# A change to a kernel

A Trainium2 kernel in Tile for eight cores. Each change is traced through the code before it is run; then its result is given, and at the end why.

## The inputs

From the reference program:

~~~python
D_MODEL = 1024
BATCH = 1
SEQ = 512
DEPTH = 2
GRID_W = 64
CTX_LEN = 256
HEAD_DIM = 64
MIX_HALF = D_MODEL // 2
N_MOD = 9
D_FF = ((8 * D_MODEL // 3 + 127) // 128) * 128
EPS = 1e-6
ROPE_THETA = 10000.0
NEG = -1e30
N_EVEN = (DEPTH + 1) // 2
N_ODD = DEPTH // 2
A_HEADS = MIX_HALF // HEAD_DIM
A_KV_HEADS = A_HEADS // 4
WINDOW = 128
A_BLOCK = 128
A_W = A_HEADS * HEAD_DIM
A_KV = A_KV_HEADS * HEAD_DIM
B_GROUPS = MIX_HALF // HEAD_DIM
B_CHUNK = 128
B_W = B_GROUPS * HEAD_DIM
EVEN_SPLIT = [A_W, A_W + A_KV, A_W + 2 * A_KV, A_W + 2 * A_KV + B_W]
EVEN_IN = A_W + 2 * A_KV + 2 * B_W
EVEN_MIX = A_W + B_W
POOL_WINDOWS = (2, 4, 8, 16)
C_GROUPS = len(POOL_WINDOWS)
C_W = MIX_HALF
C_GROUP_W = C_W // C_GROUPS
D_HEADS = MIX_HALF // HEAD_DIM
D_W = D_HEADS * HEAD_DIM
NA_ROWS = 8
NA_COLS = 16
ODD_SPLIT = [C_W, C_W + D_W, C_W + 2 * D_W]
ODD_IN = C_W + 3 * D_W
ODD_MIX = C_W + D_W
kernel_name = 'hybrid_dit_prefix_trunk'
_drawn_inputs = setup_float32
def setup_float32(seed: int = 0) -> dict:
    key = jax.random.key(0)
    ks = jax.random.split(key, 24)
    f32 = jnp.float32
    def nrm(k, shape, sd):
        return jax.random.normal(k, shape, f32) * sd
    d = D_MODEL
    return {
        'x': nrm(ks[0], (BATCH, SEQ, d), 1.0),
        'c': nrm(ks[1], (BATCH, d), 1.0),
        'ctx': nrm(ks[2], (BATCH, CTX_LEN, d), 1.0),
        'c_ctx': nrm(ks[3], (d,), 1.0),
        'ada_w': nrm(ks[4], (DEPTH, d, N_MOD * d), 0.5 * d ** -0.5),
        'ada_b': nrm(ks[5], (DEPTH, N_MOD * d), 0.02),
        'norm_g': 1.0 + nrm(ks[6], (DEPTH, 3, d), 0.05),
        'ffn_w_gu': nrm(ks[7], (DEPTH, 2, d, 2 * D_FF), d ** -0.5),
        'ffn_w_down': nrm(ks[8], (DEPTH, 2, D_FF, d), D_FF ** -0.5),
        'ev_w_in': nrm(ks[9], (N_EVEN, d, EVEN_IN), d ** -0.5),
        'ev_w_out': nrm(ks[10], (N_EVEN, EVEN_MIX, d), EVEN_MIX ** -0.5),
        'a_q_gain': 1.0 + nrm(ks[11], (N_EVEN, HEAD_DIM), 0.05),
        'a_k_gain': 1.0 + nrm(ks[12], (N_EVEN, HEAD_DIM), 0.05),
        'a_sink': nrm(ks[13], (N_EVEN, A_HEADS), 0.5),
        'b_v_gain': 1.0 + nrm(ks[14], (N_EVEN, B_W), 0.05),
        'b_ws': nrm(ks[15], (N_EVEN, B_GROUPS, B_CHUNK, B_CHUNK), B_CHUNK ** -0.5),
        'b_bias': 1.0 + nrm(ks[16], (N_EVEN, B_GROUPS, B_CHUNK), 0.1),
        'od_w_in': nrm(ks[17], (N_ODD, d, ODD_IN), d ** -0.5),
        'od_w_out': nrm(ks[18], (N_ODD, ODD_MIX, d), ODD_MIX ** -0.5),
        'c_w_pool': nrm(ks[19], (N_ODD, C_GROUPS, C_GROUP_W, C_GROUP_W), C_GROUP_W ** -0.5),
        'c_scale': 1.0 + nrm(ks[20], (N_ODD, C_W), 0.1),
        'd_q_gain': 1.0 + nrm(ks[21], (N_ODD, HEAD_DIM), 0.05),
        'd_k_gain': 1.0 + nrm(ks[22], (N_ODD, HEAD_DIM), 0.05),
        'd_rpb': nrm(ks[23], (N_ODD, D_HEADS, 2 * NA_ROWS - 1, 2 * NA_COLS - 1), 0.5),
    }
def setup_float32(seed=0):
    import zlib
    import numpy as np
    out = dict(_drawn_inputs(seed))
    spreads = {}
    factors = {'ctx': 3.138,
     'a_q_gain': 8.0,
     'a_k_gain': 8.0,
     'a_sink': 8.0,
     'b_v_gain': 8.0,
     'b_bias': 3.708,
     'c_scale': 3.056,
     'd_q_gain': 8.0,
     'd_k_gain': 8.0,
     'd_rpb': 8.0}
    for name, (base, spread) in spreads.items():
        noise = np.random.default_rng([zlib.crc32(name.encode()), seed]).standard_normal(out[name].shape)
        drawn = base * np.exp(spread * noise) if base else spread * noise
        out[name] = jnp.asarray(drawn.astype(out[name].dtype))
    for name, factor in factors.items():
        out[name] = (out[name] * factor).astype(out[name].dtype)
    return out
def setup_inputs():
    return {k: jnp.asarray(v).astype(jnp.bfloat16) for k, v in setup_float32(0).items()}
~~~

## The kernel

This version passes the check below. Parts that the changes do not touch are left out, as marked.

~~~python
import numpy as np
import ml_dtypes
from concourse import mybir
import concourse.bass as bass
from concourse.masks import make_identity
BF = mybir.dt.bfloat16
F32 = mybir.dt.float32
I32 = mybir.dt.int32
AF = mybir.ActivationFunctionType
OP = mybir.AluOpType
AX = mybir.AxisListType
ALL = ("core_a", "core_b", "hbm")
GROUPS = [list(range(8))]
EPS = 1e-6
# ... lines 15 to 26 left out
def _rope_tables():
# ... lines 28 to 33 left out
    sinv = np.concatenate([-np.sin(ar), np.sin(ar), -np.sin(ac), np.sin(ac)], 1)
    both = np.stack([cosv, sinv], 1).reshape(4, 128, 2, 64).transpose(1, 2, 0, 3)
    return np.ascontiguousarray(both).astype(np.float32)
def _window_masks():
    i = np.arange(128)[:, None]
    j = np.arange(128)[None, :]
    prev = np.where(j >= i, 0.0, -1e30)
    nxt = np.where(j <= i, 0.0, -1e30)
    return np.stack([prev, nxt], 1).astype(ml_dtypes.bfloat16)
def _col_mask():
    c = np.arange(64)
    qs = np.clip(c - 8, 0, 48)
# ... lines 46 to 52 stand in the diff
    for g, w in enumerate((2, 4, 8, 16)):
        lo = np.clip(t - w // 2, 0, 512)
        hi = np.clip(t + w - w // 2, 0, 512)
# ... lines 56 to 59 left out
    return np.ascontiguousarray(out).astype(ml_dtypes.bfloat16)
LN2 = float(np.log(2.0))
C_, P_, Q_ = (0, 0, 32), (1, 32, 32), (2, 64, 32)
FFN_AT = ("start", "g0", "g1", "g2", "part", "d3", "d7")
class K:
    def __init__(self, tc, ins, outs):
        self.tc, self.nc, self.ins, self.out = tc, tc.nc, ins, outs[0]
# ... lines 67 to 78 left out
    def ps(self):
        return self.psA.tile([128, 512], F32, name="ps", tag="ps")
    def big(self):
        return self.psB.tile([128, 1024], F32, name="big", tag="big")
    def load(self, out, in_):
        return self.nc.sync.dma_start(out=out, in_=in_)
    def dep(self, a, b):
        self.tc.add_manual_dep(a.ins, b.ins.name,
# ... lines 87 to 93 left out
    def rsqrt(self, src, n, tag, scale=1.0, eps=EPS):
        nc, wk = self.nc, self.wk
        V = nc.vector
        new = lambda s: wk.tile([128, n], F32, name="rq", tag=tag + s)
        v, y, t, u, w, o = [new(c) for c in "vytuwo"]
        V.tensor_scalar(v[:], src, scale, eps, OP.mult, OP.add)
        nc.scalar.activation(y[:], v[:].bitcast(I32), AF.Exp, scale=-0.5 * LN2 / 2 ** 23, bias=self.seedb[:])
        V.scalar_tensor_tensor(t[:], y[:], 1 / 0.375 ** 2, y[:], OP.mult, OP.mult)
        V.tensor_tensor(u[:], t[:], v[:], OP.mult)
# ... lines 103 to 122 stand in the diff
        nc.vector.memset(self.seedb[:], float(0.5 * LN2 * (127 - 0.043) + np.log(0.375)))
        self.ones_n = cst.tile([128, 128], BF, name="ones_n")
# ... lines 125 to 130 stand in the diff
                                pattern=[[1, 128]], channel_multiplier=1)
        th = cst.tile([16, 128], F32, name="th")
        nc.scalar.activation(th[:], cc[:], AF.Tanh, scale=0.5)
        nc.vector.tensor_scalar(th[:], th[:], 0.5, 0.5, OP.mult, OP.add)
        s2 = cst.tile([16, 128], BF, name="s2")
        nc.vector.tensor_tensor(s2[:], th[:], cc[:], OP.mult)
        pb = self.ps()[:].bitcast(BF)
        nc.tensor.transpose(pb[:, 0:16], s2[:], self.ident[0:16, 0:16])
        self.sc = cst.tile([128, 16], BF, name="sc")
        nc.vector.tensor_copy(self.sc[:], pb[:, 0:16])
    def setup_h(self):
        nc, cst = self.nc, self.cst
        pb = self.ps()[:].bitcast(BF)
# ... lines 144 to 150 stand in the diff
        nc.vector.tensor_copy(self.gT[:], pb[:, 0:48])
    def load_ada(self, l, gs):
        ins = self.ins
        for g in gs:
            w = 256 if g < 4 else 128
            t = self.wk.tile([128, 8, 256], BF, name="awt", tag="awt", bufs=5)
            c0 = 2048 * g
            for k in (0, 4):
                self.wload(t[:, k:k + 4, 0:w], ins["ada_w"][l].rearrange("(k p) f -> p k f", p=128)[:, k:k + 4, bass.ds(self.pid * w + c0, w)])
            b = self.wk.tile([1, 256], BF, name="abt", tag="abt", bufs=5)
            self.load(b[:, 0:w], ins["ada_b"][l:l + 1, bass.ds(self.pid * w + c0, w)])
            self.awt[l, g] = t
            self.ab[l, g] = b
    def mods(self, l, gs, nm):
        nc, tc = self.nc, self.tc
        n = sum(4 if g < 4 else 2 for g in gs)
        mine = self.cst.tile([128, n], F32, name="mm" + nm)
        every = self.cst.tile([128, 8, n], F32, name="me" + nm)
        with tc.collective(replica_groups=GROUPS, shared_outs=[every[:]], sems=1, stream="M") as cc:
            o = 0
            offs = {}
            p = self.ps()
            for g in gs:
                t, b = self.awt[l, g], self.ab[l, g]
                offs[g] = o
                for kk in range(2 if g < 4 else 1):
                    sl = slice(128 * kk, 128 * kk + 128)
                    for k in range(8):
                        nc.tensor.matmul(p[:, o:o + 2], t[:, k, sl], self.sc[:, k::8], start=(k == 0), stop=False)
                    nc.tensor.matmul(p[:, o:o + 2], b[:, sl], self.one2[:], start=False, stop=True)
                    o += 2
            nc.scalar.copy(mine[:], p[:, 0:n])
            i = cc.remote_dma_broadcast_einops(every[:], mine[:], remote_sem=cc.sems[0], repeat="R p f -> S p R f")
            cc.wait_inc(cc.sems[0], i, acquire=[every[:]])
        self.mod_src[nm] = (l, gs, offs, every)
    def mods_use(self, nm):
        nc = self.nc
        l, gs, offs, every = self.mod_src[nm]
        for g in gs:
            for v in ([2 * g, 2 * g + 1] if g < 4 else [8]):
                mv = self.cst.tile([128, 8, 2], F32, name="mv%s_%d" % (nm, v))
                if g < 4:
                    src = every[:, 4 * (v % 2):4 * (v % 2) + 4, offs[g]:offs[g] + 4].rearrange("p r (a s) -> p r a s", s=2)
                    dst = mv[:].rearrange("p (r a) s -> p r a s", a=2)
                else:
                    src, dst = every[:, :, offs[g]:offs[g] + 2], mv[:]
                j = v % 3
                sub = v // 3
                if j == 1:
                    nc.vector.tensor_copy(dst, src)
                    gs_ = self.gT[:, (l * 3 + sub) * 8:(l * 3 + sub) * 8 + 8].unsqueeze(2).to_broadcast([128, 8, 2])
                    nc.vector.scalar_tensor_tensor(mv[:], mv[:], 1.0, gs_, OP.add, OP.mult)
                elif j == 2 and sub != 1:
                    nc.vector.tensor_scalar(dst, src, 0.25, None, OP.mult)
                else:
                    nc.vector.tensor_copy(dst, src)
                self.E[l, v] = mv
    def mv(self, l, v, mb):
        s = 1 if mb[0] == 0 else 0
        return self.E[l, v][:, :, s:s + 1]
    def block(self, ags=(), a2as=()):
        outs = []
        self.sem = {}
        for sub, mb in ags:
            m, c0, n = mb
# ... lines 216 to 219 left out
        for mb in a2as:
            m, c0, n = mb
            for hh in range(2):
                got = self.got[m, hh] = self.xc.tile([128, 8, 4, n], BF, name="got", tag="got%d_%d" % (m, hh))
                self.send[m, hh] = self.xc.tile([128, 8, 4, n], BF, name="send", tag="send%d_%d" % (m, hh))
                self.sem["a", m, hh] = len(outs)
                outs.append(got[:])
        return self.tc.collective(replica_groups=GROUPS, shared_outs=outs, sems=len(outs), stream="S")
    def ag_send(self, cc, sub, mb):
        m, c0, n = mb
        za, z = self.za[m], self.z[m]
        sem = cc.sems[self.sem["g", m]]
        if sub != 1:
            i = cc.remote_dma_broadcast_einops(za[:].rearrange("p r k t -> p r (k t)"), z[:].rearrange("p k t -> p (k t)"),
                                               remote_sem=sem, repeat="R p f -> S p R f")
        else:
            i = 0
            for b in range(n // 16):
                i += cc.remote_dma_broadcast_einops(za[:, b].rearrange("p k (r t) -> p k r t", r=8), z[:, b],
                                                    remote_sem=sem, repeat="R p k t -> S p k R t")
        cc.wait_inc(sem, i, acquire=[za[:]])
    def a2a_send(self, cc, mb, hh):
        m, c0, n = mb
        got, send = self.got[m, hh], self.send[m, hh]
        sem = cc.sems[self.sem["a", m, hh]]
        i = cc.remote_dma_broadcast_einops(got[:].rearrange("p r k t -> p r (k t)"), send[:].rearrange("p r k t -> p r (k t)"),
                                           remote_sem=sem, rearrange="R p S f -> S p R f")
        cc.wait_inc(sem, i, acquire=[got[:]])
    def n_sq(self, mb, hh):
        m, c0, n = mb
        if hh == 0:
            self.sq[m] = self.wk.tile([128, 8, 32], BF, name="sq", tag="sq", bufs=3)
        k = slice(4 * hh, 4 * hh + 4)
        self.nc.scalar.activation(self.sq[m][:, k, :], self.h[:, k, c0:c0 + n], AF.Square)
# ... lines 254 to 260 stand in the diff
        p = self.ps()
        for k in range(8):
            nc.tensor.matmul(p[:, 0:n], self.ones_n[:], self.sq[m][:, k, :], start=(k == 0), stop=(k == 7))
        self.ssp[m] = p
    def n_rs(self, mb):
        m, c0, n = mb
        self.rs[m] = self.rsqrt(self.ssp[m][:, 0:n], 32, "n")
    def n_z(self, l, sub, mb):
        nc = self.nc
        m, c0, n = mb
        ha = self.ha[m]
        nc.vector.tensor_tensor(ha[:], ha[:], self.rs[m][:].unsqueeze(1).to_broadcast([128, 8, n]), OP.mult)
        if sub != 1:
            z = self.wk.tile([128, 8, n], BF, name="z", tag="z%d" % m, bufs=1)
            nc.vector.tensor_tensor(z[:], ha[:], self.mv(l, 3 * sub, mb).to_broadcast([128, 8, n]), OP.add)
        else:
            z = self.wk.tile([128, n // 16, 8, 16], BF, name="z", tag="z%d" % m, bufs=1)
            nc.vector.tensor_tensor(z[:].rearrange("p b k t -> p k b t"), ha[:].rearrange("p k (b t) -> p k b t", t=16),
                                    self.mv(l, 3 * sub, mb).unsqueeze(3).to_broadcast([128, 8, n // 16, 16]), OP.add)
        self.z[m] = z
    def reduce(self, mb, hh):
        nc, wk = self.nc, self.wk
        m, c0, n = mb
        w = 4 * n
        g = self.got[m, hh][:].rearrange("p r k t -> p r (k t)")
        a = wk.tile([128, 4, w], BF, name="ra", tag="ra")
        nc.vector.tensor_tensor(a[:], g[:, 0:4], g[:, 4:8], OP.add)
        b = wk.tile([128, 2, w], BF, name="rb", tag="rb")
        nc.vector.tensor_tensor(b[:], a[:, 0:2], a[:, 2:4], OP.add)
        c = wk.tile([128, 4, n], F32, name="rc", tag="rc")
# ... lines 291 to 296 stand in the diff
            if norm:
                self.n_sq(mb, hh)
    def N(self, l, sub, mb):
        self.n_ha(l, sub, mb)
        self.n_ss(mb)
        self.N2(l, sub, mb)
    def N2(self, l, sub, mb):
        self.n_rs(mb)
        self.n_z(l, sub, mb)
        self.ag_send(self.cc, sub, mb)
    def load_gu(self, l, f):
        i = 2 * l + f
        wg = self.wts.tile([128, 8, 704], BF, name="wg%d" % i, tag="wg", bufs=3)
        src = self.ins["ffn_w_gu"][l, f].rearrange("(k p) f -> p k f", p=128)
# ... lines 311 to 322 left out
    def copy_out(self, l, sub, mb, d, p, eng):
        m, c0, n = mb
        gate = self.mv(l, 3 * sub + 2, mb)[:, d, :]
        dst = self.send[m, d // 4][:, :, d % 4, :]
        if sub == 1:
            dst = dst.rearrange("p r (b t) -> p r b t", t=16)
            src = p[:, 0:8 * n].rearrange("p (b r t) -> p r b t", r=8, t=16)
        else:
            src = p[:, 0:8 * n].rearrange("p (r t) -> p r t", r=8)
# ... lines 332 to 335 left out
    def ffn(self, l, f, mb, hooks=None, ags=(), late=False):
        nc, wk = self.nc, self.wk
        m, c0, n = mb
# ... lines 339 to 341 left out
        def at(pt):
# ... lines 343 to 361 left out
        def down():
            wd = self.Wd[l, f]
            ps = {}
            def part(d, mts):
# ... lines 366 to 390 left out
    def attn_S(self, b, keys, mask, nbuf=3):
        nc, wk = self.nc, self.wk
# ... lines 393 to 396 left out
        while i < len(keys):
            kb = keys[i]
            mk = mask(b, kb)
            if mk is None and i + 1 < len(keys) and kb % 2 == 0 and keys[i + 1] == kb + 1 and mask(b, kb + 1) is None:
                nc.tensor.matmul(s[:, o:o + 256], q, self.kTm[kb // 2][:], start=True, stop=True, skip_group_check=True)
                o, i = o + 256, i + 2
                continue
            if mk is not None:
# ... lines 405 to 435 stand in the diff
    def attn_V(self, st, keys, out):
        nc = self.nc
        pT, rc = st
        o = self.ps()
        for j, kb in enumerate(keys):
            nc.tensor.matmul(o[:, 0:64], pT[:, 128 * j:128 * j + 128], self.v[kb], start=(j == 0), stop=(j == len(keys) - 1))
        nc.vector.tensor_scalar(out, o[:, 0:64], rc[:], None, OP.mult)
    def attn(self, todo):
        n = len(todo)
        st, tt = {}, {}
        for i in range(n + 2):
            if i < n:
                b, keys, mask, out = todo[i]
                st[i] = self.attn_S(b, keys, mask)
            if 0 <= i - 2 < n:
                self.attn_V(tt[i - 2], todo[i - 2][1], todo[i - 2][3])
            if 0 <= i - 1 < n:
                tt[i - 1] = self.attn_T(st[i - 1], len(todo[i - 1][1]))
            yield
    def out_proj(self, l, mb, mixT, wo):
        nc = self.nc
        for d in range(8):
            p = self.ps()
            nc.tensor.matmul(p[:, 0:256], wo[:, 128 * d:128 * d + 128], mixT[:], start=True, stop=True)
            self.copy_out(l, 1, mb, d, p, d % 2)
            if d % 4 == 3:
                self.a2a_send(self.cc, mb, d // 4)
    def rs_rows(self, src4, shape, tag, eps=EPS):
        nc, wk = self.nc, self.wk
        na = shape[2]
        sq = wk.tile([128, 2, na, 64], F32, name="sq2", tag=tag + "sq")
# ... lines 467 to 473 stand in the diff
        pb = self.ps()[:].bitcast(BF)
        for a in ((1, 0) if need_q else (1,)):
            for j in range(2):
# ... lines 477 to 486 stand in the diff
                self.qT[2 * m + j] = q[:, 128 * j:128 * j + 128]
    def load_even(self):
        nc, cst, ins, pid = self.nc, self.cst, self.ins, self.pid
        w = ins["ev_w_in"][0].rearrange("(k p) f -> p k f", p=128)
        self.wev = self.wts.tile([128, 8, 320], BF, name="wev", tag="wmix")
        kv = pid // 4
        for i, c0 in enumerate((pid * 64, kv * 64 + 512, kv * 64 + 640, pid * 64 + 768, pid * 64 + 1280)):
            self.wload(self.wev[:, :, 64 * i:64 * i + 64], w[:, :, bass.ds(c0, 64)])
        self.gb = cst.tile([128, 3, 64], BF, name="gb")
# ... lines 496 to 503 stand in the diff
        self.load(self.wsn[:], ins["b_ws"][0, 0])
        self.wmask = cst.tile([128, 2, 128], BF, name="wmask")
        self.load(self.wmask[:], nc.inline_tensor(_window_masks(), name="wmask_c")[:])
        self.rope = cst.tile([128, 2, 4, 64], F32, name="rope")
        self.wload(self.rope[:], nc.inline_tensor(_rope_tables(), name="rope_c")[:])
        self.woe = self.wts.tile([128, 1024], BF, name="woe", tag="wo", bufs=2)
        self.wload(self.woe[0:64], ins["ev_w_out"][0, bass.ds(pid * 64, 64)])
        self.wload(self.woe[64:128], ins["ev_w_out"][0, bass.ds(pid * 64 + 512, 64)])
    def setup_even(self):
        nc, cst = self.nc, self.cst
        gb, rope = self.gb, self.rope
        V = nc.vector
        self.gq = cst.tile([128, 2, 64], F32, name="gq")
        V.tensor_scalar(self.gq[:, 0], gb[:, 0], 0.125, None, OP.mult)
# ... lines 518 to 526 stand in the diff
        nc.tensor.transpose(pb[:, 0:128], self.wsn[:], self.ident[:])
        self.wsT = cst.tile([128, 128], BF, name="wsT")
        nc.scalar.mul(self.wsT[:], pb[:, 0:128], 0.5)
    def setup_rope(self):
        nc, cst, rope = self.nc, self.cst, self.rope
        V = nc.vector
# ... lines 533 to 537 left out
        for b in range(2):
            V.tensor_copy(s4[:, :, b], g4[:, :, 1 - b])
        for out, i, g in ((self.ropeC, 0, self.gq), (self.ropeS, 1, gsw)):
            V.tensor_tensor(out[:], rope[:, i].unsqueeze(2).to_broadcast([128, 4, 2, 64]),
                            g[:].unsqueeze(1).to_broadcast([128, 4, 2, 64]), OP.mult)
    def even_part(self, mb):
        nc, xc, wk = self.nc, self.xc, self.wk
        V = nc.vector
        m = mb[0]
        z = self.za[m]
        pt = self.big()
        p = pt[:].rearrange("p (j f) -> p j f", j=2)
# ... lines 550 to 555 stand in the diff
        rp = wk.tile([128, 2, 128], F32, name="rp", tag="rp")
        if m:
            x0 = 2 * m - 2
            fl = lambda t: t[:, x0:x0 + 2].rearrange("p t a d -> p t (a d)")
            V.tensor_tensor(rp[:], p[:, :, 0:128], fl(self.ropeC), OP.mult)
            t2 = wk.tile([128, 2, 128], F32, name="rt2", tag="rt2")
            g = lambda t: t.rearrange("p j (g b i) -> p j g b i", b=2, i=16)
            for b in range(2):
                V.tensor_tensor(g(t2[:])[:, :, :, b], g(p[:, :, 0:128])[:, :, :, 1 - b], g(fl(self.ropeS))[:, :, :, b], OP.mult)
        else:
            V.tensor_tensor(rp[:], p[:, :, 0:128], self.gq[:].rearrange("p a d -> p (a d)").unsqueeze(1).to_broadcast([128, 2, 128]), OP.mult)
# ... lines 567 to 573 stand in the diff
        self.v[2 * m], self.v[2 * m + 1] = v[:, 0], v[:, 1]
        if m:
            V.tensor_tensor(rp[:], rp[:], t2[:], OP.add)
        qr = wk.tile([128, 2, 2, 64], BF, name="qr", tag="qr")
        V.tensor_tensor(qr[:].rearrange("p j a d -> p (j a) d"), rp[:].rearrange("p j (a d) -> p (j a) d", a=2),
                        rs[:].unsqueeze(2).to_broadcast([128, 4, 64]), OP.mult)
        yield
        self.heads_T(mb, qr)
        yield
        x2 = wk.tile([128, 2, 2, 64], F32, name="x2", tag="x2")
        fl = lambda t: t[:].rearrange("p j a d -> p (j a d)")
        nc.scalar.activation(x2[:], uv[:], AF.Square)
        V.scalar_tensor_tensor(fl(x2), fl(x2), 1.0 / 0.044715, fl(uv), OP.add, OP.mult)
        nc.scalar.activation(x2[:], x2[:], AF.Tanh, scale=GELU_C * 0.044715)
        gl = wk.tile([128, 2, 2, 64], F32, name="gl", tag="gl")
# ... lines 589 to 595 stand in the diff
        yield
        pm = self.ps()
        nc.tensor.matmul(pm[:, 0:128], self.wsT[:], vb[:].rearrange("p t d -> p (t d)"), start=True, stop=True)
        cat = self.cat[m]
        V.scalar_tensor_tensor(cat[:, :, 1], pm[:, 0:128].rearrange("p (t d) -> p t d", t=2), self.gbias[:], gl[:, :, 0], OP.add, OP.mult)
        yield
    def even_out(self, l, mb):
        nc = self.nc
        m = mb[0]
        pb = self.ps()[:].bitcast(BF)
# ... lines 606 to 610 left out
    def even_item(self, b):
        mask = lambda b, kb: None if b < 2 or kb < 2 or kb == b else self.wmask[:, 0 if kb < b else 1]
        keys = [0, 1] if b < 2 else [0, 1] + list(range(max(2, b - 1), min(5, b + 1) + 1))
        return b, keys, mask, self.cat[b // 2][:, b % 2, 0]
    def load_odd(self):
        nc, cst, ins, pid = self.nc, self.cst, self.ins, self.pid
# ... lines 617 to 623 left out
        self.load(self.csc[:], ins["c_scale"][:].rearrange("o i -> i o"))
        self.gb2 = cst.tile([128, 2, 64], BF, name="gb2")
        self.load(self.gb2[:, 0], ins["d_q_gain"][0:1].to_broadcast([128, 64]))
        self.load(self.gb2[:, 1], ins["d_k_gain"][0:1].to_broadcast([128, 64]))
        self.pm = cst.tile([128, 4, 512], BF, name="pm")
        self.wload(self.pm[:], nc.inline_tensor(_pool_mats(), name="pool_c")[bass.ds(pid // 2, 1)].rearrange("o p t f -> (o p) t f"))
        rp = nc.dram_tensor("rpb_pad", [576], BF)
        rb = cst.tile([1, 576], BF, name="rb")
        nc.vector.memset(rb[:], 0.0)
        self.load(rb[:, 48:48 + 465], ins["d_rpb"][0].rearrange("o a b -> o (a b)"))
# ... lines 634 to 640 stand in the diff
        w = ins["od_w_in"][0].rearrange("(k p) f -> p k f", p=128)
        self.wod = self.wts.tile([128, 8, 256], BF, name="wod", tag="wmix")
        for i, c0 in enumerate((512, 0, 1024, 1536)):
            self.wload(self.wod[:, :, 64 * i:64 * i + 64], w[:, :, bass.ds(pid * 64 + c0, 64)])
    def setup_odd(self):
        nc, cst = self.nc, self.cst
        V = nc.vector
        self.gd = cst.tile([128, 2, 64], F32, name="gd")
        V.tensor_scalar(self.gd[:, 0], self.gb2[:, 0], 0.125, None, OP.mult)
        V.tensor_copy(self.gd[:, 1], self.gb2[:, 1])
        c32 = cst.tile([128, 1], F32, name="c32")
        V.tensor_copy(c32[:], self.csc[:])
        pb = self.ps()[:].bitcast(BF)
# ... lines 654 to 664 stand in the diff
            nc.scalar.copy(self.woo[64:128, 512 * hh:512 * hh + 512], p[64:128, :])
    def odd_part(self, mb):
        nc, xc, wk = self.nc, self.xc, self.wk
        V = nc.vector
        m = mb[0]
        z = self.za[m]
        pt = self.big()
        p = pt[:].rearrange("p (j f) -> p j f", j=2)
        c0 = 0 if m else 128
# ... lines 674 to 679 stand in the diff
        sq = wk.tile([128, 2, 2, 64], F32, name="sq2", tag="qsq")
        nc.scalar.activation(sq[:, :, 0:na], src, AF.Square)
        rp = wk.tile([128, 2, 2, 64], F32, name="rp", tag="rp")
        V.tensor_tensor(rp[:, :, a0:], src, self.gd[:, a0:].unsqueeze(1).to_broadcast([128, 2, na, 64]), OP.mult)
        ss = wk.tile([128, 2, 2], F32, name="ss2", tag="qss")
# ... lines 685 to 691 stand in the diff
        if m:
            xp = xc.tile([128, 2, 64], BF, name="xp", tag="xp%d" % m)
            nc.scalar.copy(xp[:], p[:, :, 64:128])
            self.xp[2 * m], self.xp[2 * m + 1] = xp[:, 0], xp[:, 1]
        qr = wk.tile([128, 2, 2, 64], BF, name="qr", tag="qr")
        V.tensor_tensor(qr[:, :, a0:], rp[:, :, a0:],
                        rs[:].rearrange("p (j a) -> p j a", a=2)[:, :, a0:].unsqueeze(3).to_broadcast([128, 2, na, 64]), OP.mult)
        yield
        self.heads_T(mb, qr, need_q=m != 0)
        yield
# ... lines 702 to 709 left out
    def odd_out(self, l, mb):
        nc = self.nc
        i = mb[0] - 1
        pb = self.ps()[:].bitcast(BF)
# ... lines 714 to 717 left out
    def gather_out(self, mb, cc, oe, sem):
        nc = self.nc
        m, c0, n = mb
        hb = self.xc.tile([128, 8, 32], BF, name="hb", tag="hb%d" % m)
        nc.scalar.copy(hb[:], self.h[:, :, c0:c0 + n])
        pb = self.ps()[:].bitcast(BF)
# ... lines 724 to 728 left out
        i = cc.remote_dma_broadcast_einops(oe[:], om[:], remote_sem=sem, repeat="R p f -> S p R f")
        cc.wait_inc(sem, i, acquire=[oe[:]])
# ... lines 731 to 738 left out
    def body(self):
        nc, cst, tc = self.nc, self.cst, self.tc
        self.E, self.Wg, self.Wd, self.awt, self.ab, self.mod_src = {}, {}, {}, {}, {}, {}
        self.wq, self.pace = [], 3
        self.ssp, self.sq, self.rs, self.ha, self.z, self.za = {}, {}, {}, {}, {}, {}
        self.got, self.send, self.qT, self.kT, self.kTm, self.v, self.xp, self.cat, self.mixT = {}, {}, {}, {}, {}, {}, {}, {}, {}
        C, P, Q = C_, P_, Q_
        self.setup()
# ... lines 747 to 767 stand in the diff
        self.load_down(0, 1)
        self.load_ada(1, [0, 1, 2, 3, 4])
        self.load_odd()
        self.load_gu(1, 0)
        self.load_down(1, 0)
        self.load_od_in()
# ... lines 774 to 791 stand in the diff
                for k, v in o.items():
                    out.setdefault(k, []).extend(v)
            return out
# ... lines 795 to 856 stand in the diff
                next(at)
            self.odd_out(1, P)
        for _ in range(2):
# ... lines 860 to 873 stand in the diff
def kernel(tc, ins, outs):
    K(tc, ins, outs).run()
~~~

## The check

Each version is built for the chip and then run in the instruction-level simulator with its race detector on. The run must end, and the outputs must be finite and agree with the reference within bounds. A version can fail by a data race, a semaphore race, a deadlock, NaN or inf, wrong values, a read of memory that it has not written, or a refusal by the build. The simulator fills memory that was never written with NaN and refuses most reads of bytes that still belong to an earlier tile. Tile gives a tile its slot at its first write; tiles of one tag take their slots in the order in which the code first writes them, while other ready work may be reordered; a deadlock over slots is found when the kernel is built.

## Change 1, to the kernel above

~~~diff
--- before.py
+++ after.py
@@ -46,7 +46,7 @@
     kc = np.arange(64)[None, :]
     ok = (kc >= qs[:, None]) & (kc < qs[:, None] + 16)
     m = np.where(ok, 0.0, -1e30).astype(np.float32)
-    return np.concatenate([m, m], 0)
+    return np.concatenate([m, m], 0).astype(ml_dtypes.bfloat16)
 def _pool_mats():
     t = np.arange(512)
     out = np.zeros((4, 512, 512), np.float32)
@@ -103,20 +103,25 @@
         V.scalar_tensor_tensor(w[:], u[:], -10.0 / 3, u[:], OP.add, OP.mult)
         V.scalar_tensor_tensor(o[:], w[:], 5.0, y[:], OP.add, OP.mult)
         return o
+    def rsqrt_few(self, src, n, tag, scale, eps=EPS):
+        v = self.wk.tile([128, n], F32, name="rv", tag=tag + "v")
+        self.nc.gpsimd.tensor_scalar(v[:], src, scale, eps, OP.mult, OP.add)
+        o = self.wk.tile([128, n], F32, name="ro", tag=tag + "o")
+        self.nc.gpsimd.tensor_scalar(o[:], v[:], -0.5, None, OP.pow)
+        return o
     def setup(self):
         nc, cst, ins = self.nc, self.cst, self.ins
         cc = cst.tile([16, 128], BF, name="cc")
-        self.load(cc[0:8], ins["c"][0].rearrange("(k p) -> k p", p=128))
-        self.load(cc[8:16], ins["c_ctx"][:].rearrange("(k p) -> k p", p=128))
+        nc.scalar.dma_start(out=cc[0:8], in_=ins["c"][0].rearrange("(k p) -> k p", p=128))
+        nc.scalar.dma_start(out=cc[8:16], in_=ins["c_ctx"][:].rearrange("(k p) -> k p", p=128))
         self.pid = pid = nc.sync.partition_id()
+        apid = nc.scalar.partition_id()
+        self.hin = hin = cst.tile([96, 1024], BF, name="hin")
+        nc.scalar.dma_start(out=hin[0:32], in_=ins["ctx"][0].rearrange("(b q i) f -> q b i f", b=2, q=8)[bass.ds(apid, 1)].rearrange("o b i f -> (o b) i f"))
+        nc.scalar.dma_start(out=hin[32:96], in_=ins["x"][0].rearrange("(b q i) f -> q b i f", b=4, q=8)[bass.ds(apid, 1)].rearrange("o b i f -> (o b) i f"))
         self.load_ada(0, [0])
-        self.hin = hin = cst.tile([96, 1024], BF, name="hin")
-        for b in range(2):
-            self.load(hin[16 * b:16 * b + 16], ins["ctx"][0, bass.ds(pid * 16 + 128 * b, 16)])
-        for b in range(4):
-            self.load(hin[32 + 16 * b:48 + 16 * b], ins["x"][0, bass.ds(pid * 16 + 128 * b, 16)])
         self.gin = gin = cst.tile([48, 128], BF, name="gin")
-        self.load(gin[:], ins["norm_g"].rearrange("l j (k p) -> (l j k) p", p=128))
+        nc.scalar.dma_start(out=gin[:], in_=ins["norm_g"].rearrange("l j (k p) -> (l j k) p", p=128))
         self.ident = cst.tile([128, 128], BF, name="ident")
         make_identity(nc, self.ident[:])
         self.seedb = cst.tile([128, 1], F32, name="seedb")
@@ -125,6 +130,8 @@
         nc.vector.memset(self.ones_n[:], 1.0 / 1024)
         self.one2 = cst.tile([1, 2], BF, name="one2")
         nc.vector.memset(self.one2[:], 1.0)
+        self.one1 = cst.tile([1, 128], BF, name="one1")
+        nc.vector.memset(self.one1[:], 1.0)
         self.flip = cst.tile([128, 128], BF, name="flip")
         nc.gpsimd.memset(self.flip[:], 0.0)
         nc.gpsimd.affine_select(out=self.flip[:], in_=self.flip[:], compare_op=OP.not_equal, fill=1.0, base=-127,
@@ -144,7 +151,8 @@
         for k in range(8):
             nc.tensor.transpose(pb[:, 96 * k:96 * k + 96], self.hin[:, 128 * k:128 * k + 128], self.ident[0:96, 0:96])
         self.h = cst.tile([128, 8, 96], F32, name="h")
-        nc.vector.tensor_copy(self.h[:].rearrange("p k t -> p (k t)"), pb[:, 0:768])
+        nc.vector.tensor_copy(self.h[:, 0:4].rearrange("p k t -> p (k t)"), pb[:, 0:384])
+        nc.scalar.copy(self.h[:, 4:8].rearrange("p k t -> p (k t)"), pb[:, 384:768])
         pb = self.ps()[:].bitcast(BF)
         nc.tensor.transpose(pb[:, 0:48], self.gin[:], self.ident[0:48, 0:48])
         self.gT = cst.tile([128, 48], F32, name="gT")
@@ -254,7 +262,7 @@
     def n_ha(self, l, sub, mb):
         m, c0, n = mb
         ha = self.ha[m] = self.wk.tile([128, 8, 32], F32, name="ha", tag="ha", bufs=3)
-        self.nc.vector.tensor_tensor(ha[:], self.h[:, :, c0:c0 + n], self.mv(l, 3 * sub + 1, mb).to_broadcast([128, 8, n]), OP.mult)
+        self.nc.gpsimd.tensor_tensor(ha[:], self.h[:, :, c0:c0 + n], self.mv(l, 3 * sub + 1, mb).to_broadcast([128, 8, n]), OP.mult)
     def n_ss(self, mb):
         nc = self.nc
         m, c0, n = mb
@@ -291,6 +299,17 @@
         nc.vector.tensor_tensor(c[:].rearrange("p k t -> p (k t)"), b[:, 0], b[:, 1], OP.add)
         hs = self.h[:, 4 * hh:4 * hh + 4, c0:c0 + n]
         nc.vector.tensor_tensor(hs, hs, c[:], OP.add)
+    def R_pe(self, mb, norm=True, hs=(0, 1)):
+        m, c0, n = mb
+        for hh in hs:
+            g = self.got[m, hh]
+            p = self.ps()
+            for r in range(8):
+                self.nc.tensor.matmul(p[:, 0:4 * n], self.ident[:], g[:, r].rearrange("p k t -> p (k t)"), start=(r == 0), stop=(r == 7))
+            hs_ = self.h[:, 4 * hh:4 * hh + 4, c0:c0 + n]
+            self.nc.vector.tensor_tensor(hs_, hs_, p[:, 0:4 * n].rearrange("p (k t) -> p k t", t=n), OP.add)
+            if norm:
+                self.n_sq(mb, hh)
     def R(self, mb, norm=True, hs=(0, 1)):
         for hh in hs:
             self.reduce(mb, hh)
@@ -405,31 +424,27 @@
                 nc.tensor.matmul(s[:, o:o + 128], self.ident[:], mk, start=True, stop=False, skip_group_check=True)
             nc.tensor.matmul(s[:, o:o + 128], q, self.kT[kb], start=(mk is None), stop=True, skip_group_check=True)
             o, i = o + 128, i + 1
+        w = o
+        if self.sink is not None:
+            nc.tensor.matmul(s[:, o:o + 1], self.one1[:], self.sink[:], start=True, stop=True, skip_group_check=True)
+            w = o + 1
         nm = wk.tile([128, 1], F32, name="nmax", tag="nmax", bufs=4)
-        nc.vector.tensor_reduce(nm[:], s[:, 0:o], AX.X, OP.max, negate=True)
-        sink = self.sink
-        if sink is not None:
-            nc.vector.tensor_tensor(nm[:], nm[:], sink[1][:], OP.min)
-        pr = wk.tile([128, 768], BF, name="prob", tag="prob", bufs=3)
+        nc.vector.tensor_reduce(nm[:], s[:, 0:w], AX.X, OP.max, negate=True)
+        pr = wk.tile([128, 776], BF, name="prob", tag="prob", bufs=3)
         sm = wk.tile([128, 1], F32, name="psum", tag="psum", bufs=4)
-        nc.scalar.activation(pr[:, 0:o], s[:, 0:o], AF.Exp, bias=nm[:], accum_out=sm[:])
-        es = None
-        if sink is not None:
-            es = wk.tile([128, 1], F32, name="esink", tag="esink", bufs=4)
-            nc.scalar.activation(es[:], sink[0][:], AF.Exp, bias=nm[:])
-        return pr, sm, es
+        nc.scalar.activation(pr[:, 0:w], s[:, 0:w], AF.Exp, bias=nm[:], accum_out=sm[:])
+        return pr, sm
     def attn_T(self, st, nk):
         nc, wk = self.nc, self.wk
-        pr, sm, es = st
+        pr, sm = st
         ptb = self.ps()[:].bitcast(BF)
         for j in range(nk):
             nc.tensor.transpose(ptb[:, 128 * j:128 * j + 128], pr[:, 128 * j:128 * j + 128], self.ident[:])
         pT = wk.tile([128, 768], BF, name="probT", tag="probT", bufs=3)
-        w = 128 * (nk // 2)
-        nc.vector.tensor_copy(pT[:, 0:w], ptb[:, 0:w])
+        w = 128 * (nk // 2) if nk == 6 else 0
+        if w:
+            nc.vector.tensor_copy(pT[:, 0:w], ptb[:, 0:w])
         nc.scalar.copy(pT[:, w:128 * nk], ptb[:, w:128 * nk])
-        if es is not None:
-            nc.vector.tensor_tensor(sm[:], sm[:], es[:], OP.add)
         rc = wk.tile([128, 1], F32, name="prec", tag="prec", bufs=4)
         nc.vector.reciprocal(rc[:], sm[:])
         return pT, rc
@@ -467,7 +482,7 @@
         nc.scalar.activation(sq[:], src4, AF.Square)
         ss = wk.tile([128, 2 * na], F32, name="ss2", tag=tag + "ss")
         nc.vector.tensor_reduce(ss[:], sq[:].rearrange("p j a d -> p (j a) d"), AX.X, OP.add)
-        return self.rsqrt(ss[:], 2 * na, tag, 1.0 / 64, eps)
+        return self.rsqrt_few(ss[:], 2 * na, tag, 1.0 / 64, eps)
     def heads_T(self, mb, qr, need_q=True):
         nc = self.nc
         m = mb[0]
@@ -477,10 +492,10 @@
                 o = 256 * a + 128 * j
                 nc.tensor.transpose(pb[0:64, o:o + 128], qr[:, j, a], self.ident[:])
         k = self.kTm[m] = self.xc.tile([64, 256], BF, name="kT", tag="kT%d" % m)
-        nc.vector.tensor_copy(k[:], pb[0:64, 256:512])
+        nc.scalar.copy(k[:], pb[0:64, 256:512])
         if need_q:
             q = self.xc.tile([64, 256], BF, name="qT", tag="qT%d" % m)
-            nc.scalar.copy(q[:], pb[0:64, 0:256])
+            nc.vector.tensor_copy(q[:], pb[0:64, 0:256])
         for j in range(2):
             self.kT[2 * m + j] = k[:, 128 * j:128 * j + 128]
             if need_q:
@@ -496,8 +511,8 @@
         self.load(self.gb[:, 0], ins["a_q_gain"][0:1].to_broadcast([128, 64]))
         self.load(self.gb[:, 1], ins["a_k_gain"][0:1].to_broadcast([128, 64]))
         self.load(self.gb[:, 2], ins["b_v_gain"][0:1].to_broadcast([128, 64]))
-        self.snk = cst.tile([128, 1], BF, name="snk")
-        self.load(self.snk[:], ins["a_sink"][0:1].to_broadcast([128, 1]))
+        self.snk = cst.tile([1, 1], BF, name="snk")
+        self.load(self.snk[:], ins["a_sink"][0:1])
         self.bia = cst.tile([128, 1], BF, name="bia")
         self.load(self.bia[:], ins["b_bias"][0].rearrange("o i -> i o"))
         self.wsn = cst.tile([128, 128], BF, name="wsn")
@@ -518,9 +533,6 @@
         V.tensor_copy(self.gq[:, 1], gb[:, 1])
         self.gv = cst.tile([128, 64], F32, name="gv")
         V.tensor_copy(self.gv[:], gb[:, 2])
-        self.sink_e = (cst.tile([128, 1], F32, name="sinkp"), cst.tile([128, 1], F32, name="sinkn"))
-        V.tensor_copy(self.sink_e[0][:], self.snk[:])
-        V.tensor_scalar(self.sink_e[1][:], self.snk[:], -1.0, None, OP.mult)
         self.gbias = cst.tile([128, 1], F32, name="gbias")
         V.tensor_scalar(self.gbias[:], self.bia[:], 0.5, None, OP.mult)
         pb = self.ps()[:].bitcast(BF)
@@ -550,6 +562,7 @@
         for j in range(2):
             for k in range(8):
                 nc.tensor.matmul(p[:, j, 0:320], z[:, j, k], self.wev[:, k, :], start=(k == 0), stop=(k == 7))
+            yield
         qk4 = p[:, :, 0:128].rearrange("p j (a d) -> p j a d", a=2)
         sq = wk.tile([128, 2, 2, 64], F32, name="sq2", tag="qsq")
         nc.scalar.activation(sq[:], qk4, AF.Square)
@@ -567,7 +580,7 @@
         uv = wk.tile([128, 2, 2, 64], F32, name="uv", tag="uv")
         ss = wk.tile([128, 4], F32, name="ss2", tag="qss")
         V.tensor_reduce(ss[:], sq[:].rearrange("p j a d -> p (j a) d"), AX.X, OP.add)
-        rs = self.rsqrt(ss[:], 4, "q", 1.0 / 64)
+        rs = self.rsqrt_few(ss[:], 4, "q", 1.0 / 64)
         nc.scalar.copy(uv[:].rearrange("p j a d -> p j (a d)"), p[:, :, 192:320])
         v = xc.tile([128, 2, 64], BF, name="v", tag="v%d" % m)
         nc.scalar.copy(v[:], p[:, :, 128:192])
@@ -589,7 +602,7 @@
         V.scalar_tensor_tensor(fl(gl), fl(x2), 1.0, fl(uv), OP.add, OP.mult)
         yield
         vv = wk.tile([128, 2, 64], F32, name="vv", tag="vv")
-        V.tensor_tensor(vv[:], gl[:, :, 1], self.gv[:].unsqueeze(1).to_broadcast([128, 2, 64]), OP.mult)
+        nc.gpsimd.tensor_tensor(vv[:], gl[:, :, 1], self.gv[:].unsqueeze(1).to_broadcast([128, 2, 64]), OP.mult)
         rv = self.rs_rows(gl[:, :, 1:2], [128, 2, 1, 64], "g", 4 * EPS)
         vb = wk.tile([128, 2, 64], BF, name="vb", tag="vb")
         V.tensor_tensor(vb[:], vv[:], rv[:].unsqueeze(2).to_broadcast([128, 2, 64]), OP.mult)
@@ -634,7 +647,7 @@
         self.load(rp[:].rearrange("(o f) -> o f", o=1), rb[:])
         self.rrun = cst.tile([128, 468], BF, name="rrun")
         self.load(self.rrun[:], bass.AP(rp[:].tensor, 0, [[31, 2], [1, 64], [1, 468]]))
-        self.cm = cst.tile([128, 64], F32, name="cm")
+        self.cm = cst.tile([128, 64], BF, name="cm")
         self.load(self.cm[:], nc.inline_tensor(_col_mask(), name="cmask_c")[:])
     def load_od_in(self):
         ins, pid = self.ins, self.pid
@@ -654,11 +667,14 @@
         nc.tensor.transpose(pb[:, 0:64], self.wp[:], self.ident[0:64, 0:64])
         wpT = cst.tile([128, 64], BF, name="wpT")
         V.tensor_scalar(wpT[:], pb[:, 0:64], c32[:], None, OP.mult)
-        p = self.ps()
-        nc.tensor.matmul(p[:, 0:468], self.flip[:], self.rrun[:], start=True, stop=True)
         self.tab = cst.tile([128, 14, 64], BF, name="tab")
-        src = bass.AP(p.tensor, p[:].offset, [list(p[:].ap[0]), [31, 14], [1, 64]])
-        V.tensor_tensor(self.tab[:], src, self.cm[:].unsqueeze(1).to_broadcast([128, 14, 64]), OP.add)
+        r = self.rrun[:]
+        for hh in range(2):
+            p = self.ps()
+            src = bass.AP(r.tensor, r.offset + 217 * hh, [list(r.ap[0]), [31, 7], [1, 64]])
+            nc.tensor.matmul(p[:, 0:448], self.flip[:], src, start=True, stop=False)
+            nc.tensor.matmul(p[:, 0:448], self.ident[:], self.cm[:].unsqueeze(1).to_broadcast([128, 7, 64]), start=False, stop=True)
+            nc.scalar.copy(self.tab[:, 7 * hh:7 * hh + 7], p[:, 0:448].rearrange("p (r c) -> p r c", c=64))
         for hh in range(2):
             p = self.ps()
             nc.tensor.matmul(p[64:128, :], wpT[:], self.wog[:, 512 * hh:512 * hh + 512], start=True, stop=True)
@@ -674,6 +690,7 @@
         for j in range(2):
             for k in range(8):
                 nc.tensor.matmul(p[:, j, c0:256], z[:, j, k], self.wod[:, k, c0:], start=(k == 0), stop=(k == 7))
+            yield
         a0 = 0 if m else 1
         na = 2 - a0
         src = p[:, :, 0:256].rearrange("p j (a x d) -> p j a x d", a=2, x=2)[:, :, a0:, 0]
@@ -685,7 +702,7 @@
         V.tensor_reduce(ss[:, :, a0:], sq[:, :, 0:na], AX.X, OP.add)
         if m == 0:
             V.memset(ss[:, :, 0:1], 64.0)
-        rs = self.rsqrt(ss[:].rearrange("p j a -> p (j a)"), 4, "q", 1.0 / 64)
+        rs = self.rsqrt_few(ss[:].rearrange("p j a -> p (j a)"), 4, "q", 1.0 / 64)
         v = xc.tile([128, 2, 64], BF, name="v", tag="v%d" % m)
         nc.scalar.copy(v[:], p[:, :, 192:256])
         self.v[2 * m], self.v[2 * m + 1] = v[:, 0], v[:, 1]
@@ -747,21 +764,29 @@
         self.mods(0, [0], "a")
         self.load_gu(0, 0)
         self.setup_h()
+        sq = self.wk.tile([128, 8, 96], BF, name="sq0", tag="sq0", bufs=1)
+        for i, k in ((0, slice(0, 4)), (1, slice(4, 8))):
+            nc.scalar.activation(sq[:, k], self.h[:, k], AF.Square)
+        p = self.ps()
+        for k in range(8):
+            nc.tensor.matmul(p[:, 0:96], self.ones_n[:], sq[:, k], start=(k == 0), stop=(k == 7))
+        rs = self.rsqrt(p[:, 0:96], 96, "i")
         for mb in (C, P, Q):
-            self.n_sq(mb, 0)
-            self.n_sq(mb, 1)
-            p = self.ps()
-            for k in range(8):
-                nc.tensor.matmul(p[:, 0:32], self.ones_n[:], self.sq[mb[0]][:, k, :], start=(k == 0), stop=(k == 7))
-            self.rs[mb[0]] = self.rsqrt(p[:, 0:32], 32, "i%d" % mb[0])
+            m, c0, n = mb
+            ha = self.ha[m] = self.wk.tile([128, 8, 32], F32, name="ha", tag="ha", bufs=3)
+            nc.vector.tensor_tensor(ha[:], self.h[:, :, c0:c0 + n], rs[:, c0:c0 + n].unsqueeze(1).to_broadcast([128, 8, n]), OP.mult)
         with self.block([(0, C), (0, P), (0, Q)]) as cc:
             self.mods_use("a")
             for mb in (C, P, Q):
-                self.n_ha(0, 0, mb)
-                self.n_z(0, 0, mb)
+                m, c0, n = mb
+                ha = self.ha[m]
+                nc.vector.tensor_tensor(ha[:], ha[:], self.mv(0, 1, mb).to_broadcast([128, 8, n]), OP.mult)
+                z = self.z[m] = self.wk.tile([128, 8, n], BF, name="z", tag="z%d" % m, bufs=1)
+                self.gate = nc.vector.tensor_tensor(z[:], ha[:], self.mv(0, 0, mb).to_broadcast([128, 8, n]), OP.add)
                 self.ag_send(cc, 0, mb)
-        self.load_ada(0, [1, 2, 3, 4])
+        self.load_ada(0, [1])
         self.load_down(0, 0)
+        self.load_ada(0, [2, 3, 4])
         self.load_even()
         self.pace = 2
         self.load_gu(0, 1)
@@ -774,18 +799,17 @@
         self.load_gu(1, 1)
         self.load_down(1, 1)
         def mods_b():
-            self.mods(0, [1, 2, 3, 4], "b")
+            self.mods(0, [1], "b")
             self.mods_use("b")
-        def mods_c():
-            self.mods(1, [0, 1, 2, 3, 4], "c")
-            self.mods_use("c")
+        def mods_d():
+            self.mods(0, [2, 3, 4], "d")
         nx = lambda g, k=1: (lambda: [next(g, None) for _ in range(k)])
         R = lambda mb: (lambda: self.R(mb))
         N = lambda l, sub, mb: (lambda: self.N(l, sub, mb))
-        def side(l, sub, mb, when="d3"):
+        def side(l, sub, mb):
             return {"g0": [lambda: self.R(mb, False, (0,))], "g1": [lambda: self.R(mb, False, (1,))],
                     "g2": [lambda: self.n_sq(mb, 0), lambda: self.n_sq(mb, 1), lambda: self.n_ha(l, sub, mb)],
-                    when: [lambda: self.n_ss(mb)], "d7": [lambda: self.N2(l, sub, mb)]}
+                    "part": [lambda: self.n_ss(mb), lambda: self.N2(l, sub, mb)]}
         def both(a, *more):
             out = {k: list(v) for k, v in a.items()}
             for o in more:
@@ -795,62 +819,69 @@
         for m in range(3):
             self.cat[m] = self.xc.tile([128, 2, 2, 64], BF, name="cat", tag="cat%d" % m)
         self.ffn(0, 0, C, {"g2": [mods_b]}, late=True)
-        self.ffn(0, 0, P, both(side(0, 1, C), {"start": [self.setup_even], "g2": [self.setup_rope]}), [(1, C)])
+        mods_d()
+        self.ffn(0, 0, P, both({"g0": [lambda: self.mods_use("d")]}, side(0, 1, C), {"d7": [self.setup_even, self.setup_rope]}), [(1, C)])
         ec, ep, eq = self.even_part(C), self.even_part(P), self.even_part(Q)
-        self.ffn(0, 0, Q, both(side(0, 1, P), {"g1": [nx(ec)], "g2": [nx(ec, 2)], "d3": [nx(ec)]}), [(1, P)])
-        self.sink = self.sink_e
+        self.ffn(0, 0, Q, both(side(0, 1, P), {"g2": [nx(ec, 3)]}), [(1, P)])
+        self.sink = self.snk
+        nx(ec)()
         with self.block([(1, Q)], [C]) as self.cc:
-            nx(ec)()
             atc = self.attn([self.even_item(0), self.even_item(1)])
-            next(atc)
-            next(atc)
-            self.R(Q)
+            for _ in atc:
+                pass
+            self.R_pe(Q)
             self.n_ha(0, 1, Q)
+            nx(ep)()
             self.n_ss(Q)
             nx(ep)()
-            next(atc)
-            next(atc)
             self.N2(0, 1, Q)
+            nx(ep)()
+            nx(ec, 3)()
+            nx(ep)()
             self.even_out(0, C)
-            nx(ep, 2)()
-        mods_c()
+        at = self.attn([self.even_item(b) for b in (2, 3, 4, 5)])
+        self.mods(1, [0, 1, 2, 3, 4], "c")
         with self.block([(2, C)], [P]) as self.cc:
-            nx(eq, 2)()
-            at = self.attn([self.even_item(b) for b in (2, 3, 4, 5)])
+            nx(eq, 3)()
             next(at)
             nx(ep, 3)()
+            nx(eq)()
             next(at)
-            next(at)
-            self.R(C)
+            self.R_pe(C)
             self.n_ha(0, 2, C)
             next(at)
             self.n_ss(C)
+            self.N2(0, 2, C)
+            next(at)
             self.even_out(0, P)
-            self.N2(0, 2, C)
+            next(at)
             nx(eq, 3)()
-            next(at)
             next(at)
         with self.block([(2, P)], [Q]) as self.cc:
             self.even_out(0, Q)
-            self.R(P)
+            self.R_pe(P)
             self.N(0, 2, P)
-        self.ffn(0, 1, C, both(side(0, 2, Q), {"start": [self.setup_odd]}), [(2, Q)])
+        self.ffn(0, 1, C, both(side(0, 2, Q), {"d7": [lambda: self.mods_use("c")]}), [(2, Q)])
         self.ffn(0, 1, P, side(1, 0, C), [(0, C)])
-        self.ffn(0, 1, Q, side(1, 0, P), [(0, P)])
+        self.ffn(0, 1, Q, both(side(1, 0, P), {"d7": [self.setup_odd]}), [(0, P)])
         self.ffn(1, 0, C, side(1, 0, Q), [(0, Q)])
         self.ffn(1, 0, P, side(1, 1, C), [(1, C)])
         oc, op, oq = self.odd_part(C), self.odd_part(P), self.odd_part(Q)
-        self.ffn(1, 0, Q, both(side(1, 1, P), {"g2": [nx(oc)], "d7": [nx(oc)]}), [(1, P)])
+        self.ffn(1, 0, Q, both(side(1, 1, P), {"g2": [nx(oc, 3)], "d7": [nx(oc)]}), [(1, P)])
         self.sink = None
         tab = self.tab[:].rearrange("p r c -> p (r c)")
         mask = lambda b, kb: None if kb < 2 else tab[:, 128 * (kb - b + 3):128 * (kb - b + 3) + 128]
         self.at = [self.xc.tile([128, 2, 64], BF, name="at", tag="at%d" % i) for i in range(2)]
         at = self.attn([(b, range(6), mask, self.at[b // 2 - 1][:, b % 2]) for b in range(2, 6)])
         with self.block([(1, Q)], [P]) as self.cc:
-            self.R(Q)
-            self.N(1, 1, Q)
+            self.R_pe(Q)
+            self.n_ha(1, 1, Q)
+            nx(op)()
+            self.n_ss(Q)
+            nx(op)()
+            self.N2(1, 1, Q)
             nx(op, 2)()
-            nx(oq, 2)()
+            nx(oq, 4)()
             next(at)
             self.pool()
             for _ in range(3):
@@ -860,14 +891,14 @@
             next(at)
         with self.block([(2, P)], [Q]) as self.cc:
             self.odd_out(1, Q)
-            self.R(P)
+            self.R_pe(P)
             self.N(1, 2, P)
         self.ffn(1, 1, P, side(1, 2, Q), [(2, Q)])
         self.ffn(1, 1, Q, {"g1": [lambda: self.R(P, False)]})
         oe = [self.wts.tile([128, 8, 256], BF, name="oe%d" % i, tag="wg", bufs=3) for i in range(2)]
         with tc.collective(replica_groups=GROUPS, shared_outs=[oe[0][:], oe[1][:]], sems=2, stream="S") as cc:
             self.gather_out(P, cc, oe[0], cc.sems[0])
-            self.R(Q, False)
+            self.R_pe(Q, False)
             self.gather_out(Q, cc, oe[1], cc.sems[1])
         self.store(P, oe[0])
         self.store(Q, oe[1])
~~~

### Trace

1. Hunks in order.
- `_col_mask` returns bf16.
- `rsqrt_few` is added: GpSimd `tensor_scalar`, then `OP.pow`, in tiles tagged `tag+"v"` and `tag+"o"`.
- `setup`: `cc`, `hin` and `gin` move to the scalar DMA queue, with `apid`; two `hin` loads replace six.
- `one1` [1,128] is added.
- `setup_h`: the copy to `h` is split between VectorE and ScalarE.
- `n_ha` moves to GpSimd.
- `R_pe` sums `got` on TensorE.
- `attn_S`/`attn_T`: the sink becomes one score column; `prob` is 776 wide; the copy split changes.
- `rs_rows` and the part functions use `rsqrt_few`; the `heads_T` copies swap engines.
- `snk` becomes [1,1]; `sink_e` goes.
- `even_part`/`odd_part`: one more yield per j. `vv` moves to GpSimd.
- `cm` becomes bf16; `tab` is built by two matmul groups.
- `body`: one 96-wide first norm, `mods` split into b/d, new hook places and interleaving.

2. `hin` load. The source view `(b q i) f -> q b i f` at index `apid` gives rows 128b + 16·apid + i, the old `pid * 16 + 128 * b`. Sizes: ctx 2·8·16 = 256, x 4·8·16 = 512. Destinations are partitions 0–31 and 32–95. The source is [2,16,1024] against [32,1024]; the kept `self.load(self.rrun[:], bass.AP(... [[31, 2], [1, 64], [1, 468]]))` is the same kind of pair, [2,64,468] into [128,468]. `apid` comes from `nc.scalar` and is used only on that queue. Merging `(o b)` with o of size 1 leaves b's own step. Address and order agree.

3. `setup_h`. `pb[:, 0:384]` and `pb[:, 384:768]` lie in one bank (1536 bytes) and are read by two engines. The Trainium skill (PSUM page) says ScalarE and VectorE reads of one bank × quadrant collide. Both read one tile, and Tile serialises two engines on one bank within a tensor. Closed. The same ordering covers `heads_T`.

4. First norm. `sq` is [128,8,96]; eight matmuls fill `p[:, 0:96]`, and `rsqrt` gives [128,96]. Slices c0 = 0, 32, 64 feed `ha` for C, P, Q, in three slots of `bufs=3`. Then `ha * mv(0,1)` and `+ mv(0,0)` give the old h·rs·scale + shift. `z` keeps its tag and shape for `ag_send`. Scratch growth is small: `sq0` is 1536 bytes; tags `i` are three times wider but replace three sets; `rsqrt_few` drops four tiles per tag. `self.gate` is assigned here; any reader is in lines left out.

5. GpSimd operands. Does any touch PSUM, which GpSimd cannot reach? `n_ha` reads `self.h` and `E`, both `cst` tiles. `vv` reads `gl` and `gv`, SBUF. `rsqrt_few` gets `ss` in all three callers: a `wk` tile, while in `even_part` and `odd_part` the PSUM source is read by ScalarE's Square. The wide `rsqrt` on `p[:, 0:96]` and `n_rs` stay on VectorE. The base of the power is a mean of squares plus eps, positive; for m = 0 the odd memset of 64 gives about 1. The Trainium skill does not say which ALU ops GpSimd accepts, so `OP.pow` stays a small build risk.

6. `R_pe`. `g[:, r]` is [128,4,32], hence 128 columns; eight identity matmuls, start at r = 0, stop at 7, into one bank. The fp32 sum equals the tree sum with less rounding. Columns k·32+t match `h[:, 4hh:4hh+4]`. `got` was written by the collective whose `wait_inc` acquires it.

7. Sink. `snk[:]` is filled from `a_sink[0:1]`; the old `to_broadcast([128, 1])` shows the per-core slice is [1,1]. `one1` is memset in `setup`. The matmul with K = 1, M = 128, N = 1 writes the sink to every row at column o.
- b = 0: o = 256.
- b = 2: keys 0–3, o = 512, so the column opens the second bank.
- b = 3: five keys, o = 640.
Does `start=True` there damage scores? It clears bits, not data, and every score group is already complete; nothing accumulates afterwards. All columns `0:w` are written. The maximum and `accum_out` include the sink, replacing the `OP.min` and `es` additions exactly. `pr` holds up to 768; `attn_T` reads only 128·nk columns. With nk = 2, 4, 5 w is 0 and ScalarE copies everything; with nk = 6, 384 + 384.

8. `tab`. Offsets 217·hh = 31·7·hh; the largest index is 217 + 186 + 63 = 466, below 468. Each group has 448 columns, within one bank. Flip then identity times `cm` gives reversed bias plus mask, unreversed as before; -1e30 times identity zeros stays finite. `cm` dtype matches its source. Rows 7hh..7hh+6 cover 14. The 3-D moving operand against a 448-column output has equal counts; TensorE's limits hold. The Trainium skill does not say how a builder compares those shapes.

9. Modulations. g = 1 gives v 2, 3; [2,3,4] gives 4–8. `ffn(0,0,C)` needs v 2 in its down half, after `mods_b` at g2. `side(0,1,C)` calls `n_ha` (v 4) at g2, after `mods_use("d")` at g0. Layer 1's `E` is first read in `ffn(0,1,P)`, after `mods_use("c")` at d7 of `ffn(0,1,C)`.
`awt` has five slots: 1 + 1 + 3 for layer 0. Layer 1's five wait for mods a, b, d; those depend only on loads coded earlier, so no cycle appears.

10. Generators. `even_part` now has seven stages: j0, j1, norms, heads, gelu, gate norm, mix.
- ec: 3 in `ffn(0,0,Q)`, 1 before the block, 3 inside: 7 before `even_out(0, C)`. `atc` starts after stage 4, so `kTm[0]` and `qT` exist.
- ep: four single steps, then 3: 7.
- eq: 3, 1, 3: 7.
`at` step 1 takes b = 2, needing kT 0–3 (ep's heads done). Step 2 takes b = 3, needing kT 4; `nx(eq)()` stands just before. Step 4 runs `attn_V` for b = 3, then `even_out(0, P)` reads cat[1]. Six steps finish b = 5 before `even_out(0, Q)`.
`odd_part` has four stages: oc 3 + 1, op 1 + 1 + 2, oq 4, all before `next(at)` and `pool`. `setup_even` and `setup_rope` at d7 of P precede ec; `setup_odd` precedes oc.

11. Slots. ec's `uv` now lives until stage 5, past ep's stage 3 write of `uv`; then ep's past eq's. Does this close a cycle? ec's stage 5 reads depend on nothing of ep, so likely not, given a second slot. The `big` tile of ep spans stages 1–3 with no other `big` first written between, since `atc` is exhausted first. `ssp[Q]` is held over matmuls that take no `ps`.

12. The "part" hook. `n_ss` and `N2` move there, and `N2` calls `ag_send(self.cc, ...)`. `FFN_AT` names "part" already, but whether `self.cc` is open at that point is decided in lines 343 to 390, left out. A `ps` request there waits for the reads of an earlier `ps` tile.

13. Weighing. No printed line gives a missing write, an illegal memory or a dependency cycle. The riskiest new access is `attn_S(3)` reading kT 4, closed by `nx(eq)()` before the second `next(at)`. What remains is unseen: the "part" position and the build's acceptance of GpSimd pow. The forecast is a pass.

Verdict before the run: it passes the check (chance of passing: 75 in 100).

### Result

The version was refused by the build.

~~~text
AssertionError: tensor_scalar on nc.gpsimd: op0=pow and op1=bypass must each be one of bypass, add, subtract, mult, max, min, is_equal, is_gt, is_ge, is_le, is_lt, the Pool engine's TENSOR_SCALAR op set (neuron-cc: NCC_IXCG966 "Instruction engine check failed (Pool)"; a bit-vector op pair is a Vector-engine-only form there, NCC_IBIR766). not_equal and the bit-vector ops run on nc.vector.tensor_scalar; divide, pow, mod and abs_max on neither engine's tensor_scalar
~~~

## Trying a fix

The message refuses op0=pow on nc.gpsimd. It comes from the second `tensor_scalar` of `rsqrt_few`, `tensor_scalar(o[:], v[:], -0.5, None, OP.pow)`, whose absent second operation is the printed op1=bypass. Steps 5 and 13 left this as a build risk. Neither engine's `tensor_scalar` takes pow, so moving that line to VectorE cures nothing. All three callers, `rs_rows`, `even_part` and `odd_part`, share the helper. A repair must supply the inverse root from accepted operations. The seed that `rsqrt` takes from Exp over the bits of `v`, with its one polynomial refinement, needs only add and mult once each three-operand step is split, so the arithmetic can stay on GpSimd as the change wants. The other printed GpSimd `tensor_scalar` uses mult and add; `n_ha` and `vv` are `tensor_tensor` mult.

~~~diff
--- before.py
+++ after.py
@@ -106,7 +106,18 @@
     def rsqrt_few(self, src, n, tag, scale, eps=EPS):
         v = self.wk.tile([128, n], F32, name="rv", tag=tag + "v")
-        self.nc.gpsimd.tensor_scalar(v[:], src, scale, eps, OP.mult, OP.add)
+        G = self.nc.gpsimd
+        G.tensor_scalar(v[:], src, scale, eps, OP.mult, OP.add)
+        y = self.wk.tile([128, n], F32, name="ry", tag=tag + "y")
+        self.nc.scalar.activation(y[:], v[:].bitcast(I32), AF.Exp, scale=-0.5 * LN2 / 2 ** 23, bias=self.seedb[:])
+        t = self.wk.tile([128, n], F32, name="rt", tag=tag + "t")
+        G.tensor_tensor(t[:], y[:], y[:], OP.mult)
+        u = self.wk.tile([128, n], F32, name="ru", tag=tag + "u")
+        G.tensor_tensor(u[:], t[:], v[:], OP.mult)
+        w = self.wk.tile([128, n], F32, name="rw", tag=tag + "w")
+        G.tensor_scalar(w[:], u[:], 1 / 0.375 ** 2, -10.0 / 3, OP.mult, OP.add)
+        G.tensor_tensor(w[:], w[:], u[:], OP.mult)
+        G.tensor_scalar(w[:], w[:], 1 / 0.375 ** 2, 5.0, OP.mult, OP.add)
         o = self.wk.tile([128, n], F32, name="ro", tag=tag + "o")
-        self.nc.gpsimd.tensor_scalar(o[:], v[:], -0.5, None, OP.pow)
+        G.tensor_tensor(o[:], w[:], y[:], OP.mult)
         return o
     def setup(self):
~~~

Every GpSimd operation in the helper is now mult or add. With k = 1/0.375², the result is ((k·u − 10/3)·k·u + 5)·y, the polynomial of `rsqrt`. Its six tags of at most four fp32 values per partition are those that the earlier version held, so space should suffice. The build stopped early, so the three-dimensional moving operands of `tab`, the "part" hook and the slot order remain untested; those weigh more than the arithmetic. Chance of passing: 77 in 100.

The patched version passed the check.

The run confirms that the refused pow was the only fault the check met; the patched version was not run on a chip. The patch cures that fault: seven GpSimd instructions using only add or mult, and one ScalarE Exp, compute the root. It keeps this work off VectorE, but gives up the two-instruction form and the freedom from ScalarE. The `tab` operands, the "part" hook and the slot order passed along with it, none tested alone.

## Why change 1 failed

The deciding rule is one of the build, and the message itself is its source: both operations of a GpSimd `tensor_scalar` have to belong to that engine's set for the instruction. Before the change these rows were protected by `rsqrt`, which takes its seed from a ScalarE Exp and applies only add and mult on VectorE.

On a chip. The build refuses this version, so no program exists and nothing reaches a chip.

The trace in hindsight. Step 5 met the line and left it. It checked that no GpSimd operand lies in PSUM and that the base is positive, then wrote "so `OP.pow` stays a small build risk". The size of that risk was assumed. The print offered a warning: the passing kernel's `rsqrt` works through an Exp seed and polynomial steps, and no printed line of that kernel uses `OP.pow` or a GpSimd `tensor_scalar`. Its printed GpSimd work is a memset and a select, so the change brought in an operation and an instruction form without a printed precedent on that engine. The exact set is a rule of the build and could not be derived from those lines, but the missing precedent called for more than a small risk. Step 13 then ranked the kT 4 read as the riskiest new access and listed GpSimd pow only among what remained unseen.

Step 8 had left a second question to the build, how it compares the operand shapes; the patched version keeps those matmuls and passed. Step 11's interleaving rests on the slot count of `uv`, which is not printed. The patched version keeps that interleaving, and no slot deadlock arose.

To carry over. When a change moves arithmetic to GpSimd `tensor_scalar`, check each of op0 and op1 against that engine's op set; pow is refused there, and an Exp seed refined with add and mult gives the inverse root in operations that the build accepts.
